# A change to a kernel

A Trainium2 kernel in Tile for eight cores. Each change is traced through the code before it is run; then its result is given, and at the end why.

## The inputs

From the reference program:

~~~python
D_MODEL = 1024
BATCH = 1
SEQ = 512
DEPTH = 2
GRID_W = 64
CTX_LEN = 256
D_MIX = D_MODEL
N_GROUPS_MIX = 4
GROUP_W = D_MIX // N_GROUPS_MIX
D_FF = 4 * D_MODEL
NORM_EPS = 1e-6
GN_EPS = 1e-5
CONV_K = 31
CONV_NORM_GROUPS = 4
RW_HEAD = 64
RW_HEADS = GROUP_W // RW_HEAD
RW_DECAY_LORA = 64
RW_A_LORA = 64
RW_GATE_LORA = 128
RW_LNX_EPS = 64e-5
POOL_WINDOWS = (2, 4, 8, 16)
POOL_CH = GROUP_W // len(POOL_WINDOWS)
MLA_HEADS = 4
MLA_NOPE = 64
MLA_ROPE = 32
MLA_V = 64
MLA_Q_RANK = 256
MLA_KV_RANK = 128
ROPE_BASE = 10000.0
Q_BLOCK = 128
N_CONV_IN = 2 * GROUP_W
N_POOL_IN = GROUP_W
N_Q_IN = MLA_Q_RANK
N_RW_IN = 3 * GROUP_W + RW_GATE_LORA + 2 * RW_DECAY_LORA + 2 * RW_A_LORA
N_KV_IN = MLA_KV_RANK + MLA_ROPE
OFF_POOL = N_CONV_IN
OFF_Q = OFF_POOL + N_POOL_IN
OFF_RW = OFF_Q + N_Q_IN
OFF_KV = OFF_RW + N_RW_IN
P_IN = OFF_KV + N_KV_IN
RW_R = 0
RW_K = GROUP_W
RW_V = 2 * GROUP_W
RW_G = 3 * GROUP_W
RW_W = RW_G + RW_GATE_LORA
RW_A = RW_W + 2 * RW_DECAY_LORA
~~~

The reference program's inputs, by name, type and shape, before any split over the cores:

~~~text
x: bfloat16 [1, 512, 1024]
c: bfloat16 [1, 1024]
ctx: bfloat16 [1, 256, 1024]
c_ctx: bfloat16 [1024]
ada_w: bfloat16 [2, 1024, 6144]
ada_b: bfloat16 [2, 6144]
norm1_g: bfloat16 [2, 1024]
norm2_g: bfloat16 [2, 1024]
w_in: bfloat16 [2, 1024, 2336]
w_out: bfloat16 [2, 1024, 1024]
conv_dw: bfloat16 [2, 31, 256]
conv_db: bfloat16 [2, 256]
conv_gn_g: bfloat16 [2, 256]
conv_gn_b: bfloat16 [2, 256]
conv_pw: bfloat16 [2, 256, 256]
pool_w: bfloat16 [2, 4, 64, 64]
pool_scale: bfloat16 [2, 256]
rw_mu_prev: bfloat16 [2, 1152]
rw_mu_next: bfloat16 [2, 1152]
rw_w0: bfloat16 [2, 2, 256]
rw_w2: bfloat16 [2, 2, 64, 256]
rw_a0: bfloat16 [2, 2, 256]
rw_a2: bfloat16 [2, 2, 64, 256]
rw_g2: bfloat16 [2, 128, 256]
rw_kk: bfloat16 [2, 256]
rw_ka: bfloat16 [2, 256]
rw_rk: bfloat16 [2, 4, 64]
rw_lnx_g: bfloat16 [2, 256]
rw_lnx_b: bfloat16 [2, 256]
mla_qn_g: bfloat16 [2, 256]
mla_wuq: bfloat16 [2, 256, 384]
mla_kvn_g: bfloat16 [2, 128]
mla_wukv: bfloat16 [2, 128, 512]
mlp_w1: bfloat16 [2, 1024, 4096]
mlp_w2: bfloat16 [2, 4096, 1024]
final_g: bfloat16 [1024]
~~~

## The kernel

This version passes the check below. Parts that the changes do not touch are left out, as marked.

~~~python
import contextlib
import numpy as np
import ml_dtypes
import concourse.bass as bass
from concourse import mybir
F = mybir.ActivationFunctionType
A = mybir.AluOpType
AX = mybir.AxisListType
BF = mybir.dt.bfloat16
F32 = mybir.dt.float32
G8 = [list(range(8))]
ALL8 = ("core_a", "core_b", "hbm")
# ... lines 13 to 70 left out
def kernel(tc, ins, outs):
    nc = tc.nc
    V, S, P, T, DQ = nc.vector, nc.scalar, nc.gpsimd, nc.tensor, nc.sync
# ... lines 74 to 85 left out
    with tc.sbuf_pool(name="sb", bufs=1) as sb, tc.psum_pool(name="pA", bufs=4) as pA, \
# ... lines 87 to 99 left out
        def act(out, in_, f, **k):
            return S.activation(out, in_, f, **k)
# ... lines 102 to 133 left out
        P.dma_start(out=cb[:], in_=cb_d[bass.ds(pid, 1)].rearrange("a p f -> (a p) f"))
        cf = st("cf", [128, 259], F32)
        P.dma_start(out=cf[:], in_=cf_d[bass.ds(pid, 1)].rearrange("a p f -> (a p) f"))
# ... lines 137 to 162 left out
        pb3 = st("pb3", [128, 3, 771])
        P.memset(pb3[:, :, 0:1], 0.0)
        P.memset(pb3[:, :, 257:258], 0.0)
        P.memset(pb3[:, :, 770:771], 0.0)
# ... lines 167 to 197 left out
        def load_in(l, dep=None, part=0):
            if part != 2:
                W = {}
# ... lines 201 to 203 left out
            else:
                W = W0
# ... lines 206 to 222 left out
        act(sth[:], p0[:, 0:16], F.Tanh, scale=0.5)
        sraw = st("sraw", [128, 16], F32)
        W0 = load_in(0, None, 1)
# ... lines 226 to 230 left out
        next(lp)
# ... lines 232 to 260 left out
        def load_out(l, W, dep):
            W["out"] = st("w_out", [128, 8, 1024])
            wo = ins["w_out"][l].rearrange("(k p) c -> p k c", p=128)
            for k in range(0, 8, 2):
                later(dep, W["out"][:, k:k + 2, :], wo[:, k:k + 2, :])
        def load_mlp(l, W, dep):
            W["w1"] = st("w1", [128, 8, 512])
            w1 = ins["mlp_w1"][l].rearrange("(k p) c -> p k c", p=128)
            W["w2"] = st("w2", [128, 4, 1024])
            w2 = ins["mlp_w2"][l].rearrange("(k p) c -> p k c", p=128)
            for k in range(2):
                later(dep, W["w1"][:, 4 * k:4 * k + 4, :], w1[:, 4 * k:4 * k + 4, :])
            for k in range(2):
                later(dep, W["w2"][:, 2 * k:2 * k + 2, :], w2[:, 2 * k:2 * k + 2, :])
        mines = {}
        def ada(l):
            if l == 0:
                aw = aw0
            else:
                aw = aw1["t"]
            p = pb()
            for m in range(6):
                if m == 4:
                    yield
                for k in range(8):
                    mm(p[:, 4 * m:4 * m + 4], aw[:, k, 128 * m:128 * m + 128], svec[:, :, k], start=(k == 0), stop=(k == 7))
            mine = st("mod_mine", [128, 6, 2], F32)
            pv = p[:, 0:24].rearrange("p (m s) -> p m s", s=4)
            tt(mine[:], pv[:, :, 0:2], bc(parA[:, l, 16:22], 2, 2), A.add)
            mines[l] = tt(mine[:], mine[:], pv[:, :, 2:4], A.add)
            mod = st(f"mod{l}", [128, 8, 6, 2], F32)
            exchange([(mod[:], mine[:], dict(repeat="R p m s -> S p R m s"))])
            yield
            m6 = mod[:].rearrange("p r m s -> p (r m) s").rearrange("p (j k) s -> p j k s", k=8)
            gm = st(f"gm{l}", [128, 2, 8, 2], F32)
            for i, (j, r) in enumerate(((1, 0), (4, 8))):
                stt(gm[:, i], m6[:, j], 1.0, bc(parA[:, l, r:r + 8], 2, 2), A.add, A.mult)
            return m6, gm
# ... lines 299 to 302 left out
        def rms_rep(n, pool=pa, a=0):
            sq = st("sq", [128, 8, 96])
            act(sq[:, :, 0:n], x[:, :, a:a + n], F.Square)
# ... lines 306 to 352 left out
        def layer(l, W, m6, gm, hooks):
# ... lines 354 to 369 left out
            hooks["start"](mk_dgs)
# ... lines 371 to 373 left out
            hooks["normed"](hlast, mk_dgs)
# ... lines 375 to 388 left out
            with tc.manual_schedule(engines=MAN):
# ... lines 390 to 403 left out
                exchange([(pb3[:, m, a:b].rearrange("p (R t) -> p R t", R=8), src[:, m, :, c:d], dict(rearrange="R p S t -> S p R t"))
# ... lines 405 to 416 left out
            act(scr[:], pq[0:96, 0:256], F.Square, accum_out=ss2[:, 0:1])
            scr2 = st("scr2", [96, 128], tag="sqk")
            act(scr2[:], pq[0:96, 256:384], F.Square, accum_out=ss2[:, 1:2])
# ... lines 420 to 439 left out
            def kv_thread():
# ... lines 441 to 469 left out
                exchange([(ckv[:], QN[:, 2], dict(repeat="R p a t -> S p R a t")),
                          (krT[:], krm[:], dict(repeat="R p t -> S p R t")),
                          (ckt[:], ctm[:], dict(repeat="R p t -> S p R t"))])
                kv["t"] = QN, ckv, ckt, krT
            def own_thread():
                tcg = st("tcg", [128, 192], F32)
                act(tcg[:], p3_[:, 192:384], F.Tanh, scale=0.5)
# ... lines 477 to 483 left out
                exchange([(Eall[:, 1:9], own[:], dict(repeat="R p f t -> S p R f t"))])
            def groupnorm(src_ps, eps, nm):
# ... lines 486 to 495 left out
                xc = st(nm + "xc", [96, 256], F32, tag=dict(cg_="sq", rg_="Z0")[nm])
# ... lines 497 to 507 left out
            def pool_thread():
# ... lines 509 to 526 left out
                tt(s8[:, 0:NB, 4:59], s4[:, 1, 0:NB, 2:57], s4[:, 1, 0:NB, 6:61], A.add, eng=P)
                P.tensor_copy(win[0:64, 0, 0:NB], s2[0:64, 0, 0:NB, 15:47])
                P.tensor_copy(win[64:128, 0, 0:NB], s4[64:128, 0, 0:NB, 15:47])
                P.tensor_copy(win[0:64, 1, 0:NB], s8[0:64, 0:NB, 15:47])
                tt(win[64:128, 1, 0:NB], s8[64:128, 0:NB, 11:43], s8[64:128, 0:NB, 19:51], A.add, eng=P)
                yield
                dl = st("dl", [128, 2, 3, 32])
                ypl = st("ypl", [128, 2, 96])
                for a in range(2):
                    iv = invc[:, a, 0:NT].rearrange("p (b t) -> p b t", t=32)
                    tt(win[:, a, 0:NB], win[:, a, 0:NB], iv, A.mult, eng=P)
                    tt(dl[:, a, 0:NB], win[:, a, 0:NB], up[:, a, 0:NB, 15:47], A.subtract, eng=P)
                yield
                pp = pa()
                for a in range(2):
                    mm(pp[:, 96 * a:96 * a + NT], W["poolw"][:, a, :], dl[:, a, 0:NB].rearrange("p b t -> p (b t)"))
                for a in range(2):
                    act(ypl[:, a, 0:NT], pp[:, 96 * a:96 * a + NT], F.Copy, scale=par[:, 68 + a:69 + a])
                yd["ypl"] = ypl
                yield
                cg = st("cg", [128, 1], F32)
                tt(cg[:], muc(3, 0), muc(3, 1), A.add)
                ts(cg[:], cg[:], -1.0, 1.0, A.mult, A.add)
                zg = st("zg", [128, 3, 32], F32)
                ts(zg[:, 0:NB], pgs[:, 0:NB, 15:47], cg[:], None, A.mult)
                stt(zg[:, 0:NB], pgs[:, 0:NB, 14:46], muc(3, 0), zg[:, 0:NB], A.mult, A.add)
                stt(zg[:, 0:NB], pgs[:, 0:NB, 16:48], muc(3, 1), zg[:, 0:NB], A.mult, A.add)
                tg = st("tg", [128, 96], F32)
                act(tg[:, 0:NT], zg[:, 0:NB].rearrange("p b t -> p (b t)"), F.Tanh, scale=0.5)
                yield
                sgt = st("sgt", [128, 96])
                ts(sgt[:, 0:NT], tg[:, 0:NT], 0.5, 0.5, A.mult, A.add)
                yield
                pgt = pa()
                for a in range(2):
                    mm(pgt[:, 96 * a:96 * a + NT], W["g2"][:, 128 * a:128 * a + 128], sgt[:, 0:NT])
                gate = st("gate", [128, 2, 96])
                S.copy(gate[:, :, 0:NT], pgt[:, 0:192].rearrange("p (h t) -> p h t", t=96)[:, :, 0:NT])
                yd["gate"] = gate
            def conv_thread():
                cv = st("cv", [128, 2, 96])
                pcv = pc()
                for a in range(2):
                    for j in range(31):
                        for q in QS:
                            mm(pcv[q, 96 * a:96 * a + NT], hooks["cvd"][q, 2 * j + a, :], uc[q, a, 0:NB, j:j + 32], start=(j == 0), stop=(j == 30))
                        if j % 6 == 5:
                            yield
                for a in range(2):
                    act(cv[:, a, 0:NT], pcv[:, 96 * a:96 * a + NT], F.Identity, scale=0.5, bias=par[:, 62 + a:63 + a])
                yd["cv"] = True
                yield
                pt = pa(BF)
                for a in range(2):
                    tr(pt[0:NT, 128 * a:128 * a + 128], cv[:, a, 0:NT], ident[:])
                yield
                xh = yield from groupnorm(pt[0:NT, 0:256], 1e-5, "cg_")
                yield
                pt2 = pa(BF)
                for a in range(2):
                    tr(pt2[:, 96 * a:96 * a + NT], xh[0:NT, 128 * a:128 * a + 128], ident[0:NT, 0:NT])
                gh = st("gh", [128, 4], F32)
                ts(gh[:], par[:, 64:68], 0.5, None, A.mult)
                yield
                zc = st("zc", [128, 2, 96], F32)
                tcv = st("tcv", [128, 2, 96], F32)
# ... lines 593 to 600 stand in the diff
                for m in range(2):
                    pcv = pa()
                    for a in range(2):
                        mm(pcv[:, 0:NT], W["pw"][:, a, 128 * m:128 * m + 128], scv[:, a, 0:NT], start=(a == 0), stop=(a == 1))
                    S.copy(ycv[:, m, 0:NT], pcv[:, 0:NT])
                yd["ycv"] = ycv
            def att_thread():
                QN, ckv, ckt, krT = kv["t"]
                sc = 96.0 ** -0.5
                wq4 = W["wuq"][:].rearrange("p k (h c) -> p k h c", h=4)
                wkv4 = W["wukv"][:].rearrange("p (h two v) -> p h two v", h=4, two=2)
                pt = pb(BF)
                for hh in range(4):
                    o = 64 * (hh % 2)
                    tr(pt[o:o + 64, 128 * (hh // 2):128 * (hh // 2) + 128], wkv4[:, hh, 0, :], ident[:])
                wukT = st("wukT", [128, 2, 128])
                S.copy(wukT[:].rearrange("p a c -> p (a c)"), pt[:, 0:256])
                def hilo(dst, ps, direct=False):
                    if direct:
                        S.copy(dst[0], ps)
                        tt(dst[1], ps, dst[0], A.subtract)
                        return
                    f = st("hlf", [128, 2, 96], F32, tag="tcg")
                    S.copy(f[:, :, 0:NT], ps)
                    S.copy(dst[0], f[:, :, 0:NT])
                    tt(dst[1], f[:, :, 0:NT], dst[0], A.subtract, eng=P)
                yield
                pqn = pb()
                for hh in range(4):
                    o = 64 * (hh % 2)
                    n_ = 0
                    for k in range(2):
                        for a in range(2):
                            mm(pqn[o:o + 64, 96 * (hh // 2):96 * (hh // 2) + NT], wq4[:, k, hh, 0:64], QN[:, k, a, 0:NT], start=(n_ == 0), stop=(n_ == 3))
                            n_ += 1
                qn2 = st("qn2", [128, 2, 2, 96])
                hilo((qn2[:, 0, :, 0:NT], qn2[:, 1, :, 0:NT]), pqn[:, 0:192].rearrange("p (a t) -> p a t", t=96)[:, :, 0:NT], True)
                yield
                qab = st("qab", [128, 2, 4, 96])
                for e in range(2):
                    if e:
                        yield
                    pqa = pb()
                    q = slice(64 * e, 64 * e + 64)
                    for hp in range(2):
                        for a in range(2):
                            mm(pqa[:, 96 * hp:96 * hp + NT], wukT[q, hp, :], qn2[q, a, hp, 0:NT], start=(a == 0), stop=(a == 1))
                    qd = qab[:].rearrange("p a (hp e) t -> p a hp e t", e=2)
                    hilo((qd[:, 0, :, e, 0:NT], qd[:, 1, :, e, 0:NT]), pqa[:, 0:192].rearrange("p (a t) -> p a t", t=96)[:, :, 0:NT])
                yield
                pqr = pb()
                n_ = 0
                for k in range(2):
                    for a in range(2):
                        mm(pqr[0:NT, 0:128], QN[:, k, a, 0:NT], wq4[:, k, :, 64:96], start=(n_ == 0), stop=(n_ == 3))
                        n_ += 1
                qrf = st("qrf", [96, 4, 32], F32)
                qrs = st("qrs", [96, 4, 32], F32, tag="sq")
                S.copy(qrs[0:NT], pqr[0:NT, 0:128].rearrange("p (h c) -> p h c", h=4))
                rope(qrf[0:NT], qrs[0:NT], 4, NT, "qr", P)
                qst = st("qst", [96, 4, 3, 32])
                stack(qst[0:NT], qrf[0:NT], 1, P)
                yield
                pt = pb(BF)
                for hh in range(4):
                    tr(pt[0:96, 96 * hh:96 * hh + NT], qst[0:NT, hh].rearrange("p a c -> p (a c)"), ident[0:NT, 0:NT])
# ... lines 667 to 673 left out
                def softmax(parts, name, pr):
# ... lines 675 to 682 left out
                    for i, (ps, d) in enumerate(parts):
                        act(d, ps.rearrange("p (r t) -> p r t", r=d.shape[1]), F.Exp, scale=sc, bias=mx[:, 2:3], accum_out=sm[:, i:i + 1])
# ... lines 685 to 698 left out
                def out_rows(pool, c, n, inv, put):
# ... lines 700 to 707 left out
                    act(yt[:, c, :], po[:, 0:64], F.Copy, scale=inv)
# ... lines 709 to 744 left out
                threads["h0"] = pair(0, pb, pb)
                threads["h1"] = pair(1, pc, pc)
                if l == 0:
                    threads["hc"] = context(pb)
            def runs(r, g, o, n):
                if o + 128 * n <= 771:
                    return pb3[r, g, o:o + 128 * n].rearrange("q (i u) -> q i u", u=128)[:, :, 0:64]
                return pb3[r, g, o - 64:o - 64 + 128 * n].rearrange("q (i u) -> q i u", u=128)[:, :, 64:128]
# ... lines 753 to 755 left out
                    for t in range(3):
                        for p in range(2):
                            for r in range(2):
                                mm(z[r][QS[p], 64 * i0:64 * i0 + 64 * n], dgs[g][QS[r], t, :], runs(QS[r], g, o + 64 * p + t, n), start=(t == 0), stop=(t == 2))
                return z
            lo = slice(64, 128)
            DM, DC = 0, 0
            wsrc = hooks["wsrc"]
            SVf = st("SVf", [128, 12, 64])
            SVb = st("SVb", [128, 12, 64])
            BV = st("BV", [128, 12, 64])
            v = lambda t: t[lo, 0:384].rearrange("p (i t) -> p i t", t=64)
            par2 = lambda t, p: t[lo].rearrange("v (i p) t -> v i p t", p=2)[:, :, p, :]
            v3 = lambda t: t[:].rearrange("p (i t) -> p i t", t=64)
            p3 = lambda t: t[:, 0:384].rearrange("p (i t) -> p i t", t=64)
            rkb = st("rkb", [128, 64])
            ts(rkb[:], hdc(3).broadcast_to([128, 64]), 1.0, None, A.mult)
            a0h = st("a0h", [128, 1], F32)
            ts(a0h[:], hdc(2), 0.5, None, A.mult)
            hka = st("hka", [128, 2], F32)
            ts(hka[:, 0:1], hdc(1), -1.0, 1.0, A.mult, A.add)
            def value_thread():
                for p in range(2):
                    pv_ = pc()
                    for i in range(6):
                        c = 2 * i + p
                        o = (0 if c < 4 else 1) + 64 * c
                        for t in range(3):
                            mm(pv_[lo, 64 * i:64 * i + 64], pb3[:, 2, o + t:o + t + 64], dgs[2][:, t, :], start=(t == 0), stop=(t == 2))
                    S.copy(par2(SVf, p), v(pv_))
                    yield
                S.copy(SVb[lo], SVf[lo])
                for p in range(2):
                    pe = pc()
                    for i in range(6):
                        mm(pe[0:64, i:i + 1], lw[QS[p], i, :], ones_c[QS[p], :])
                    act(EC[:, :, p], pe[0:64, 0:6], F.Exp)
                ECv = EC[:].rearrange("v i p -> v (i p)")
                ts(ECf[:], ECv, dsel[0:64, 0:1], None, A.mult)
                ts(ECb[:], ECv, dsel[0:64, 1:2], None, A.mult)
                yield
                for p in range(2):
                    pk = pc()
                    for i in range(6):
                        mm(pk[lo, 64 * i:64 * i + 64], BK[QS[p], i, 1, :], Rt[QS[p], i, :])
                    tt(par2(base, p)[:, :, 0:64], v(pk), bc(mINC[lo], 1, 6), A.mult)
                    yield
                    pbn = pc()
                    for i in range(6):
                        mm(pbn[lo, 64 * i:64 * i + 64], rkd[QS[p], 64 * i:64 * i + 64], rkb[QS[p], :])
                    tt(par2(BV, p), v(pbn), par2(SVf, p), A.mult)
                    yield
                    pk = pc()
                    for i in range(6):
                        mm(pk[lo, 64 * i:64 * i + 64], BK[QS[p], i, 1, :], I2[QS[p], :])
                    S.copy(par2(base, p)[:, :, 64:128], v(pk))
                    S.copy(base[0:64].rearrange("v (i p) t -> v i p t", p=2)[:, :, p, 0:64], Rt[QS[p]])
                    yield
                for c0 in (0, 6):
                    pbv = pc()
                    for c in range(c0, c0 + 6):
                        mm(pbv[0:64, 64 * (c - c0):64 * (c - c0) + 64], BV[lo, c, :], I2[lo, :])
                    S.copy(YB[:, 1, c0:c0 + 6, :].rearrange("p c t -> p (c t)"), pbv[0:64, 0:384])
                    yield
            EC = st("EC", [64, 6, 2], F32)
            ECf = st("ECf", [64, 12], F32)
# ... lines 822 to 829 stand in the diff
                for _ in range(n):
                    if next(threads[nm], 0) == 0:
                        return
            fill("kv", 2)
            fill("own")
            zw, za = shift2(0)
            fill("kv")
            th = st("th", [128, 384])
            act(th[:], zw[:, 0:384], F.Tanh)
            zal = st("zal", [128, 384])
            V.tensor_copy(zal[:], za[:, 0:384])
            zr, zk = shift2(1)
            zks = st("zks", [128, 384])
            S.copy(zks[:], zk[:, 0:384])
            fill("kv")
            pw_ = pa()
            mm(pw_[:, 0:384], ones_r[:], bc(W["w0"], 1, 6), start=True, stop=False)
            for i in range(6):
                for q in QS:
                    mm(pw_[q, 64 * i:64 * i + 64], th[q, 64 * i:64 * i + 64], W["w2d"][q], start=False, stop=True)
            pal = pa()
            for q in QS:
                mm(pal[q, 0:384], W["a2d"][q], zal[q, :])
            sg = st("sgw", [128, 384])
            act(sg[:], pw_[:, 0:384], F.Tanh, scale=0.5)
            kkr = st("kkr", [128, 384])
            ts(kkr[:], zks[:], hdc(0), None, A.mult)
            sqk = st("sqk", [128, 384])
            tt(sqk[:], kkr[:], kkr[:], A.mult)
            tha = st("tha", [128, 384])
            act(tha[:], pal[:, 0:384], F.Tanh, scale=0.5, bias=a0h[:])
            zrs = st("zrs", [128, 384], tag="Uo")
            S.copy(zrs[:], zr[:, 0:384])
            lw = st("lw", [128, 6, 64])
            ts(lw[:].rearrange("p i k -> p (i k)"), sg[:], -CDEC, -CDEC, A.mult, A.add)
            ssk = pa()
            for i in range(6):
                for q in QS:
                    mm(ssk[q, i:i + 1], sqk[q, 64 * i:64 * i + 64], ones_c[q, :])
            Eis = st("Eis", [128, 6, 128])
            Ein = st("Ein", [128, 6, 64])
            for hh in range(2):
                pl = pa()
                for i in range(3):
                    for q in QS:
                        mm(pl[q, 128 * i:128 * i + 128], lw[q, 3 * hh + i, :], TRI[q, :])
                plv = pl[:, 0:384].rearrange("p (i c) -> p i c", c=128)
                act(Ein[:, 3 * hh:3 * hh + 3, :], plv[:, :, 0:64], F.Exp, scale=-1.0)
                act(Eis[:, 3 * hh:3 * hh + 3, :], plv, F.Exp)
            D2 = st("D2", [128, 6], F32)
            ts(D2[:], ssk[:, 0:6], 1e-24, None, A.max)
            V.reciprocal(D2[:], D2[:])
            dD = st("dD", [128, 6, 64])
            tt(dD[:], bc(I2, 1, 6), bc(D2[:], 2, 64), A.mult)
            fill("kv", 2)
            pD = pa()
            for q in QS:
                mm(pD[q, 0:384], ones64[q, :], dD[q].rearrange("p i t -> p (i t)"))
            av = st("av", [128, 384], tag="sgw")
            ts(av[:], tha[:], 0.5, 0.5, A.mult, A.add)
            uv = st("uv", [128, 384], tag="th")
            ts(uv[:], av[:], hdc(1), hka[:, 0:1], A.mult, A.add)
            kd = st("kd", [128, 384])
            tt(kd[:], zks[:], uv[:], A.mult)
            t1 = st("t1", [128, 384], tag="zal")
            tt(t1[:], kkr[:], av[:], A.mult)
            fill("att", 1)
            kkn = st("kkn", [128, 384])
            tt(kkn[:], kkr[:], pD[:, 0:384], A.mult)
            AR = st("AR", [128, 6, 2, 64])
            BK = st("BK", [128, 6, 2, 64])
            At = AR[:, :, 0, :]
            Rt = AR[:, :, 1, :]
            rkd = st("rkd", [128, 384])
            tt(rkd[:], zrs[:], kd[:], A.mult, eng=P)
            fill("own")
            def warm(ps, n):
                for _ in range(n):
                    mm(ps[:, 0:512], ident[:], wsrc[:, 0:512])
            def mmp(d, lhsT, rhs, i0=0, n=6):
                ps = pa()
                w = rhs(0, QS[0]).shape[-1]
                warm(ps, d)
                for i in range(i0, i0 + n):
                    for q in QS:
                        first = mm(ps[q, w * (i - i0):w * (i - i0) + w], lhsT(i, q), rhs(i, q))
                if d < 0:
                    hooks["gathered"](first)
                return ps[:, 0:w * n].rearrange("p (i t) -> p i t", t=w)
            sel = lambda t: (lambda i, q: t[q, i, :])
            flat2 = lambda t: (lambda i, q: t[q, i].rearrange("p a t -> p (a t)"))
            Q = st("Q0", [128, 6, 64])
            U = st("U0", [128, 6, 64])
            Uo = st("Uo", [128, 6, 64])
            AA = st("AA", [128, 6, 128])
            Z = st("Z0", [128, 6, 128])
            M1 = st("M1", [128, 6, 64])
            pus, pvs = [], []
            for hh in range(2):
                sl = slice(3 * hh, 3 * hh + 3)
                tt(BK[:, sl, 0, :], v3(t1)[:, sl], Ein[:, sl], A.mult)
                tt(At[:, sl], v3(kkn)[:, sl], Eis[:, sl, 64:128], A.mult)
                tt(BK[:, sl, 1, :], v3(kd)[:, sl], Ein[:, sl], A.mult)
                tt(Rt[:, sl], v3(zrs)[:, sl], Eis[:, sl, 0:64], A.mult)
                pvs.append(mmp(hh - 1, lambda i, q: AR[q, i, 0, :], flat2(BK), 3 * hh, 3))
                pus.append(mmp(0, lambda i, q: BK[q, i, 0, :], flat2(AR), 3 * hh, 3))
            zraw = st("zraw", [128, 6, 128], tag="Z1")
            for hh in range(2):
                sl = slice(3 * hh, 3 * hh + 3)
                tt(Q[:, sl, :], pvs[hh][:, :, 0:64], bc(mQA[:, 0:64], 1, 3), A.mult)
                tt(U[:, sl, :], pus[hh][:, :, 0:64], bc(mUR[:, 0:64], 1, 3), A.mult)
                S.copy(AA[:, sl, 64:128], pvs[hh][:, :, 64:128])
                S.copy(zraw[:, sl, :], pus[hh])
# ... lines 943 to 950 stand in the diff
                    tt(t[:], ps, add[:], A.add)
                elif eng is S:
                    S.copy(t[:], ps)
                else:
                    V.tensor_copy(t[:], ps)
                return t
            def zstep(lhsT, Zi, name, neg=False):
                Zn = st(name, [128, 6, 128], tag=dict(Z2="Z0").get(name, name))
                for hh in range(2):
                    sl = slice(3 * hh, 3 * hh + 3)
                    pz = mmp(DM if hh == 0 else 0, sel(lhsT), sel(Zi), 3 * hh, 3)
                    if neg:
                        stt(Zn[:, sl, :], Zi[:, sl, :], -1.0, pz, A.mult, A.subtract)
                    else:
                        tt(Zn[:, sl, :], pz, Zi[:, sl, :], A.add)
                return Zn
            pu, pv = mmp(DM, sel(Q), sel(U)), mmp(0, sel(U), sel(Q))
            U2, Q2 = ev("U2", pu, S), ev("Q2", pv, V)
            fill("val")
            fill("att")
            pT = pc(BF)
            for i in range(6):
                for q in QS:
                    tr(pT[q, 64 * i:64 * i + 64], BK[q, i, 0, :], ident[q, q])
                    tr(pT[q, 384 + 64 * i:448 + 64 * i], AR[q, i, 0, :], ident[q, q])
            pu, pv = mmp(DM, sel(Q2), sel(U2)), mmp(0, sel(U2), sel(M1))
            U4, M2 = ev("U4", pu, S), ev("M2", pv, V, M1)
            S.copy(Z[:, :, 64:128], pT[:, 0:384].rearrange("p (i t) -> p i t", t=64))
            S.copy(AA[:, :, 0:64], pT[:, 384:768].rearrange("p (i t) -> p i t", t=64))
            fill("val")
            M3 = ev("M3", mmp(DM, sel(U4), sel(M2)), V, M2)
            fill("val")
            fill("att")
            pn, pnt = mmp(DM, sel(M3), sel(Uo)), mmp(0, sel(Uo), sel(M3))
            N, NT_ = ev("N1", pn, S), ev("NT1", pnt, V)
            Z1 = st("Z1", [128, 6, 128])
            for hh in range(2):
                pz = mmp(0, sel(M3), sel(Z), 3 * hh, 3)
                (S.copy if hh else V.tensor_copy)(Z1[:, 3 * hh:3 * hh + 3, :], pz)
            fill("val")
            fill("att")
            pn, pnt = mmp(DM, sel(NT_), sel(N)), mmp(0, sel(N), sel(NT_))
            N2, NT2 = ev("N2", pn, S), ev("NT2", pnt, S)
            Z2 = zstep(NT_, Z1, "Z2")
            fill("val")
# ... lines 996 to 1007 stand in the diff
            for g in range(2):
                pws = [pb(), pb()] if g else [pa(), pa()]
                for ii in range(3):
                    for p in range(2):
                        mm(pws[p][:, 128 * ii:128 * ii + 128], ident[:], base[:, 6 * g + 2 * ii + p, :], start=(ii == 0), stop=False)
                pwg.append(pws)
            for g in range(2):
                pws = pwg[g]
                for ii in range(3):
                    for p in range(2):
# ... lines 1018 to 1025 stand in the diff
            begun = set()
            FILL = [("val", "conv"), ("val", "att"), ("h0",), ("h0",), ("h0",), ("h0", "pool"), ("h0", "conv"), ("h0", "conv", "pool"), ("h0", "conv"), ("h0", "conv", "pool"), ()]
            def y_part(c, lhsT, rhs):
                b = c // 6
                mm(pys[b][0:64, 64 * (c % 6):64 * (c % 6) + 64], lhsT, rhs, start=(b not in begun), stop=True)
                begun.add(b)
            for n in range(12):
                cf_, cb_ = of[n], ob[n]
                if n < 11:
                    pf, pbk = pa(), pa()
                    warm(pf, DC)
                    mm(pf[0:64, 0:64], Wt[:, cf_, 64:128], SVf[:, cf_, :])
                    ts(SVf[0:64, of[n + 1], :], pf[0:64, 0:64], ECf[:, cf_:cf_ + 1], None, A.mult)
                    mm(pbk[0:64, 0:64], Wt[:, cb_, 64:128], SVb[:, cb_, :])
                    act(SVb[0:64, ob[n + 1], :], pbk[0:64, 0:64], F.Copy, scale=ECb[:, cb_:cb_ + 1])
                y_part(cf_, SVf[:, cf_, :], Wt[:, cf_, 0:64])
                y_part(cb_, SVb[0:64, cb_, :], Wt[0:64, cb_, 0:64])
                if n < 11:
                    for nm in FILL[n]:
                        fill(nm)
            S.copy(YB[:, 0, 0:6, :].rearrange("p c t -> p (c t)"), pys[0][0:64, 0:384])
            V.tensor_copy(YB[:, 0, 6:12, :].rearrange("p c t -> p (c t)"), pys[1][0:64, 0:384])
            def rwkv_out_thread():
                yrp = pa()
                for hh in range(4):
                    for d in range(2):
                        first = mm(yrp[0:NT, 64 * hh:64 * hh + 64], YR[:, 2 * hh + d, 0, 0:NT], I2[0:64, :], start=(d == 0), stop=(d == 1))
                hooks["turned"](first)
                xhr = yield from groupnorm(yrp[0:NT, 0:256], 64e-5, "rg_")
                yield
                pbs = pa()
                for hh in range(4):
                    for d in range(2):
                        mm(pbs[64 * (hh % 2):64 * (hh % 2) + 64, 96 * (hh // 2):96 * (hh // 2) + NT], I2[0:64, :], YR[:, 2 * hh + d, 1, 0:NT], start=(d == 0), stop=(d == 1))
                yrt = st("yrt", [128, 2, 96], F32)
                for a in range(2):
                    act(yrt[:, a, 0:NT], pbs[:, 96 * a:96 * a + NT], F.Identity, bias=par[:, 75 + a:76 + a])
                yield
                pt = pa(BF)
                for a in range(2):
                    tr(pt[:, 96 * a:96 * a + NT], xhr[0:NT, 128 * a:128 * a + 128], ident[0:NT, 0:NT])
                yield
                yrw = st("yrw", [128, 2, 96])
                for a in range(2):
                    stt(yrt[:, a, 0:NT], pt[:, 96 * a:96 * a + NT], par[:, 73 + a:74 + a], yrt[:, a, 0:NT], A.mult, A.add)
                tt(yrw[:, :, 0:NT], yrt[:, :, 0:NT], yd["gate"][:, :, 0:NT], A.mult)
                yd["yrw"] = yrw
            YR = st("YR", [64, 8, 2, 96])
            prs = [(YR[:, :, a, 0:64], YB[:, a, 4:12, :], dict(rearrange="R v S t -> S v R t")) for a in range(2)]
            if l == 0:
                prs += [(YR[:, :, a, 64:96], YB[:, a, 0:4, :].rearrange("v c (u t) -> v (c u) t", t=32),
                         dict(rearrange="R v S t -> S v R t")) for a in range(2)]
            exchange(prs)
            mper = 4
            pos = []
            def out_part(po, m0, parts, first):
                for m in range(m0, m0 + mper):
                    for k, src in parts:
                        mm(po[:, NT * (m - m0):NT * (m - m0) + NT], W["out"][:, k, 128 * m:128 * m + 128], src[:, k % 2, 0:NT],
                           start=(first and m == m0 and k == 0), stop=(k == 3))
            def out_thread():
                for nm in ("pool", "conv"):
                    fill(nm, 40)
                for i in range(8 // mper):
                    pos.append(pb())
                for i in range(8 // mper):
                    out_part(pos[i], mper * i, [(k, yd[("ycv", "", "ypl")[k // 2]]) for k in (0, 1, 4, 5)], True)
                    yield
                for nm in ("h0", "h1", "hc"):
                    if nm in threads:
                        fill(nm, 40)
                for i in range(8 // mper):
# ... lines 1098 to 1105 stand in the diff
                    while not yd.get("cv"):
                        fill("conv")
                elif nm in threads:
                    fill(nm)
            fill("rwo", 9)
            fill("out", 9)
            yrw = yd["yrw"]
            rt = st("rtmp", [128, 8, 96], F32, tag="hid")
            for i, po in enumerate(pos):
                out_part(po, mper * i, ((2, yrw), (3, yrw)), False)
                hooks["res"] = resid(po[:, 0:mper * NT].rearrange("p (m t) -> p m t", t=NT), mper * i, mper, 0, [sg for sg in SEG if sg[1] < NT], m6, 2, rt, V if i else P)
            ms_.__exit__(None, None, None)
            PCS = [[(1, 64, 96)], [(0, 0, 64)]] if l == 0 else [[(0, 0, 32)], [(0, 32, 64)]]
            OFF = [pc[0][1] for pc in PCS]
            HTS = [pc[0][2] - pc[0][1] for pc in PCS]
            h2 = [st(f"h2_{c}", [128, 8, HTS[c]], tag=("kkn", "zks")[c] if HTS[c] < 64 else "Wt") for c in range(2)]
            bases = [0, HTS[0], HTS[0] + HTS[1]]
            blk = [hflat[:, 64 * bases[c]:64 * bases[c + 1]].rearrange("p (r k t) -> p r k t", r=8, k=8) for c in range(2)]
            def h2at(a, b):
                c = OFF.index(a)
                return h2[c][:, :, 0:b - a]
            with tc.collective(replica_groups=G8, shared_outs=blk, sems=2) as cc:
                def send(c):
                    cc.remote_dma_broadcast_einops(blk[c], h2[c][:], remote_sem=cc.sems[c], repeat="R p k t -> S p R k t")
                n2last = norm_mod(h2at, PCS, gm[:, 1], m6, 3, NT, send)
                for c in range(2):
                    cc.wait_inc(cc.sems[c], 16, acquire=[blk[c]])
            hooks["normed2"](n2last)
            hid = st("hid", [128, 4, 8 * NT])
            for c in range(2):
                NC = 8 * HTS[c]
                for m in range(4):
                    ph = pa()
                    for k in range(8):
                        first = mm(ph[:, 0:NC], W["w1"][:, k, 128 * m:128 * m + 128], blk[c][:, :, k, :], start=(k == 0), stop=(k == 7))
                        if c == m == k == 0:
                            hooks["gathered2"](first)
                    rl = sb.tile([128, 512], BF, name="rl", tag="pr", bufs=2)
                    act(rl[:, 0:NC], ph[:, 0:NC], F.Relu)
                    tt(hid[:, m, 8 * bases[c]:8 * bases[c + 1]], rl[:, 0:NC], rl[:, 0:NC], A.mult)
            mo = st("mo", [128, 6144], tag="big2")
            mov = [mo[:, 64 * bases[c]:64 * bases[c + 1]].rearrange("p (r m t) -> p r m t", r=8, m=8) for c in range(2)]
            with tc.collective(replica_groups=G8, shared_outs=blk, sems=2) as cc:
                for c in (1, 0):
                    NC = 8 * HTS[c]
                    for m in range(8):
                        ph = pa()
                        for k in range(4):
                            mm(ph[:, 0:NC], W["w2"][:, k, 128 * m:128 * m + 128], hid[:, k, 8 * bases[c]:8 * bases[c + 1]], start=(k == 0), stop=(k == 3))
                        dst = mov[c][:, :, m, :]
                        src = ph[:, 0:NC].rearrange("p (r t) -> p r t", r=8)
                        if m % 2:
                            S.copy(dst, src)
                        else:
                            V.tensor_copy(dst, src)
                    cc.remote_dma_broadcast_einops(blk[c], mov[c], remote_sem=cc.sems[c], rearrange="R p S m t -> S p R m t")
                for c in (1, 0):
                    cc.wait_inc(cc.sems[c], 16, acquire=[blk[c]])
            rt = st("rtmp", [128, 8, 96], F32, tag="hid")
            for c in (1, 0):
                NC = 8 * HTS[c]
                pr = pb()
                for r in range(8):
                    mm(pr[:, 0:NC], ident[:], blk[c][:, r], start=(r == 0), stop=(r == 7))
                hooks["end"] = resid(pr[:, 0:NC].rearrange("p (m t) -> p m t", m=8), 0, 8, OFF[c], PCS[c], m6, 5, rt)
        def finish_ada(g):
            while True:
                try:
                    next(g)
                except StopIteration as e:
                    return e.value
        ada0 = ada(0)
        next(ada0)
        parA = st("parA", [128, 2, 32], F32)
        p0 = pa(BF)
        for l in range(2):
            tr(p0[:, 32 * l:32 * l + 32], RA[:, l, :], ident[0:32, 0:32])
        V.tensor_copy(identf[:], ident[:])
        V.tensor_copy(parA[:].rearrange("p l c -> p (l c)"), p0[:, 0:64])
        next(ada0)
        x = st("x", [128, 8, 96], F32)
        p0 = pa(BF)
        for k in range(8):
            tr(p0[:, 96 * k:96 * k + 96], xin[:, 128 * k:128 * k + 128], ident[0:96, 0:96])
        xfirst = V.tensor_copy(x[:].rearrange("p k t -> p (k t)"), p0[:, 0:768])
        m60, gm0 = finish_ada(ada0)
        load_in(0, mines[0], 2)
        SW["w2d"] = st("w2d", [128, 2, 64])
        SW["a2d"] = st("a2d", [128, 2, 64])
        for h in range(2):
            DQ.dma_start(out=SW["w2d"][64 * h:64 * h + 64], in_=ins["rw_w2"][:, 0].rearrange("l p c -> p l c"))
            DQ.dma_start(out=SW["a2d"][64 * h:64 * h + 64], in_=ins["rw_a2"][:, 0].rearrange("l p c -> p l c"))
        SW["w0"] = st("w0", [1, 2, 64])
        DQ.dma_start(out=SW["w0"][:], in_=ins["rw_w0"][:, 0].unsqueeze(0))
        for nm in ("w2d", "a2d", "w0", "poolw"):
            W0[nm] = SW[nm][:, 0]
        load_cp(0, W0)
        load_mix(0, W0, None)
        aw1, nx, cvds = {}, {}, {}
        def start0(mk):
            def one():
                V.memset(SW["poolw"][:], 0.0)
                V.tensor_copy(base[0:64, :, 64:128], bc(I2[0:64], 1, 12))
                next(lp)
            def two():
                next(lp)
                mk(0)
            gaps.extend((one, two))
        def normed0(inst, mk):
            mk(1)
            mk(2)
            next(lp)
            ms0.__exit__(None, None, None)
            load_poolw()
            with tc.issue_after(inst.ins):
                hk0["cvd"] = conv_diags(0, V)
        def normed1(inst, mk):
# ... lines 1223 to 1251 stand in the diff
        hk1["prev"] = hk0["end"]
        with tc.issue_after(hk0["res"].ins):
            mod1 = finish_ada(nx["ada"])
        layer(1, nx["W"], *mod1, hk1)
        R = rms_rep(64)
        xo = st("xo", [128, 8, 64], tag="h")
        xr = st("xr", [128, 8, 96], F32, tag="YB")
        tt(xr[:, :, 0:64], x[:, :, 0:64], bc(R[:, 0:64], 1, 8), A.mult)
        for k in range(8):
            ts(xo[:, k, :], xr[:, k, 0:64], pars[:, 0, 77 + k:78 + k], None, A.mult)
        pt = pa(BF)
        for k in range(8):
            tr(pt[0:64, 128 * k:128 * k + 128], xo[:, k, :], ident[:])
        om = st("om", [64, 1024], tag="ckt")
        V.tensor_copy(om[:], pt[0:64, 0:1024])
        oall = st("oall", [64, 8, 1024], tag="w_out")
        exchange([(oall[:], om[:], dict(repeat="R p f -> S p R f"))])
        DQ.dma_start(out=outs[0][0].rearrange("(r p) f -> p r f", p=64), in_=oall[:])
~~~

## The check

Each version is built for the chip and then run in the instruction-level simulator with its race detector on. The run must end, and the outputs must be finite and agree with the reference within bounds. A version can fail by a data race, a semaphore race, a deadlock, NaN or inf, wrong values, a read of memory that it has not written, or a refusal by the build. The simulator fills memory that was never written with NaN and refuses most reads of bytes that still belong to an earlier tile. Tile gives a tile its slot at its first write; tiles of one tag take their slots in the order in which the code first writes them, while other ready work may be reordered; a deadlock over slots is found when the kernel is built. The race detector takes semaphore waits and drains, with what follows from them, as order. Queue order serves between TensorE's matmuls and transposes, except in the row-tile case below; on another engine it does not order a compute instruction's write after an earlier compute instruction's read, whatever the distance. It also counts as data races, when nothing orders them, two engines on one PSUM bank and 32-partition quadrant, reads included; two matmuls from different row tiles of one tiling mode into one bank and quadrant; and two Pool instructions in which different Q7 cores both read or both write the same 16 partitions, the cores being counted from each operand's start partition. A wait on an engine's compute instruction covers its earlier compute instructions. Most reads of SBUF or PSUM bytes last written under another tensor's name are refused, padding included.

## Change 1, to the kernel above

~~~diff
--- before.py
+++ after.py
@@ -593,8 +593,9 @@
                 scv = st("scv", [128, 2, 96])
                 for a in range(2):
                     o = pt2[:, 96 * a:96 * a + NT]
+                    act(tcv[:, a, 0:NT], o, F.Tanh, scale=gh[:, a:a + 1], bias=gh[:, 2 + a:3 + a])
                     ts(zc[:, a, 0:NT], o, gh[:, a:a + 1], gh[:, 2 + a:3 + a], A.mult, A.add)
-                    act(tcv[:, a, 0:NT], o, F.Tanh, scale=gh[:, a:a + 1], bias=gh[:, 2 + a:3 + a])
+                for a in range(2):
                     stt(scv[:, a, 0:NT], tcv[:, a, 0:NT], 1.0, zc[:, a, 0:NT], A.add, A.mult)
                 yield
                 ycv = st("ycv", [128, 2, 96])
@@ -822,8 +823,6 @@
             ECb = st("ECb", [64, 12], F32)
             YB = st("YB", [64, 2, 12, 64])
             threads = dict(kv=kv_thread(), own=own_thread(), pool=pool_thread(), conv=conv_thread(), att=att_thread(), val=value_thread())
-            if hooks["mixed"]:
-                threads["ada"] = hooks["mixed"]()
             def fill(nm, n=1):
                 if nm not in threads:
                     return
@@ -943,8 +942,8 @@
             tt(M1[:], Q[:], bc(I2, 1, 6), A.add)
             tt(Uo[:], zraw[:, :, 0:64], bc(mUo, 1, 6), A.mult, eng=P)
             tt(Z[:, :, 0:64], zraw[:, :, 64:128], bc(mINC, 1, 6), A.mult, eng=P)
+            fill("pool")
             tt(AA[:, :, 64:128], AA[:, :, 64:128], bc(mQA[:, 64:128], 1, 6), A.mult, eng=P)
-            fill("pool")
             def ev(name, ps, eng, add=None):
                 t = st(name, [128, 6, 64], tag=dict(N1="U0", NT1="Q0", N2="U2", NT2="Q2", NT4="U4", M2="tha", M3="kkr").get(name, name))
                 if add is not None:
@@ -996,12 +995,15 @@
             fill("att")
             NT4 = ev("NT4", mmp(DM, sel(N2), sel(NT2)), S)
             fill("val")
+            fill("conv")
             Z3 = zstep(NT2, Z2, "Z1")
             fill("val")
-            fill("ada")
+            fill("conv")
+            P.memset(SVf[0:64, 0, :], 0.0)
+            P.memset(SVb[0:64, 3, :], 0.0)
             Z = zstep(NT4, Z3, "Z2", neg=True)
-            fill("val", 2)
-            fill("conv")
+            fill("val")
+            fill("conv", 2)
             Wt = st("Wt", [128, 12, 128])
             Wv = Wt[:].rearrange("q (g i p) t -> q g i p t", p=2, g=2)
             pwg = []
@@ -1018,8 +1020,6 @@
                         mm(pws[p][:, 128 * ii:128 * ii + 128], AA[QS[p], 3 * g + ii, :], Z[QS[p], 3 * g + ii, :], start=False, stop=True)
                 V.tensor_copy(Wv[:, g, :, 0, :], pws[0][:, 0:384].rearrange("q (i t) -> q i t", t=128))
                 S.copy(Wv[:, g, :, 1, :], pws[1][:, 0:384].rearrange("q (i t) -> q i t", t=128))
-            P.memset(SVf[0:64, 0, :], 0.0)
-            P.memset(SVb[0:64, 3, :], 0.0)
             of = list(range(12))
             ob = [3, 2, 1, 0] + list(range(11, 3, -1))
             pys = [pa(), pa()]
@@ -1098,8 +1098,8 @@
                     out_part(pos[i], mper * i, [(k, yd["yat"]) for k in (6, 7)], False)
                 yield
             threads["out"] = out_thread()
-            ORDER = """h0 h1 h1 conv* hc h1 pool h1 pool conv h1 hc conv h1 h1 hc pool rwo conv h0 h1 rwo h0 hc conv h1 rwo conv hc h0 rwo h1 conv rwo hc
-                h1 h0 hc out h1 out rwo hc out"""
+            ORDER = """h0 h1 h1 conv* h1 hc pool rwo h1 pool conv hc conv h1 rwo h1 hc pool conv rwo h0 h1 hc conv h1 rwo conv hc h0 rwo h1 conv
+                hc h1 h0 hc out h1 out hc out"""
             threads["rwo"] = rwkv_out_thread()
             for nm in ORDER.split():
                 if nm == "conv*":
@@ -1223,29 +1223,27 @@
             for g in range(3):
                 mk(g)
         def gathered0(inst):
+            load_out(0, W0, inst)
+            load_mlp(0, W0, inst)
             aw1["t"] = st("ada_w", [128, 8, 768], tag="big2")
             src = ins["ada_w"][1].rearrange("(k p) c -> p k c", p=128)
             for m in range(3):
                 later(inst, aw1["t"][:, :, 256 * m:256 * m + 256], src[:, :, 256 * m:256 * m + 256])
-            load_out(0, W0, inst)
-            load_mlp(0, W0, inst)
         def turned0(inst):
             nx["W"] = load_in(1, inst)
             for nm in ("w2d", "a2d", "w0", "poolw"):
                 nx["W"][nm] = SW[nm][:, 1]
-        def mixed0():
-            nx["ada"] = ada(1)
-            next(nx["ada"])
-            next(nx["ada"])
-            yield
         def gathered2_0(inst):
             load_mix(1, nx["W"], inst)
             load_out(1, nx["W"], inst)
         def normed2_0(inst):
+            nx["ada"] = ada(1)
+            next(nx["ada"])
+            next(nx["ada"])
             with tc.issue_after(inst.ins):
                 hk1["cvd"] = conv_diags(1, V)
-        hk0 = dict(turned=turned0, prev=xfirst, wsrc=pb3[:].rearrange("p a t -> p (a t)"), normed2=normed2_0, normed=normed0, start=start0, gathered=gathered0, mixed=mixed0, gathered2=gathered2_0)
-        hk1 = dict(turned=lambda i: None, normed2=lambda i: None, normed=normed1, start=lambda mk: None, gathered=lambda i: load_mlp(1, nx["W"], i), mixed=None, gathered2=lambda i: None)
+        hk0 = dict(turned=turned0, prev=xfirst, wsrc=pb3[:].rearrange("p a t -> p (a t)"), normed2=normed2_0, normed=normed0, start=start0, gathered=gathered0, gathered2=gathered2_0)
+        hk1 = dict(turned=lambda i: None, normed2=lambda i: None, normed=normed1, start=lambda mk: None, gathered=lambda i: load_mlp(1, nx["W"], i), gathered2=lambda i: None)
         layer(0, W0, m60, gm0, hk0)
         load_cp(1, nx["W"])
         hk1["wsrc"] = hk0["wsrc"]
~~~

### Trace

1. The hunks, in order.
 - 593: the Tanh moves before the `ts` on `pt2`, and `stt` gets its own loop. Touches `zc`, `tcv`, `scv`.
 - 822: thread `ada` is removed.
 - 943: `fill("pool")` moves before the Pool multiply of `AA[:, :, 64:128]`.
 - 996: adds `fill("conv")` twice and moves the two memsets of `SVf`/`SVb` up. `fill("val", 2)` becomes `fill("val")`, and `fill("conv")` becomes `fill("conv", 2)`. `fill("ada")` goes.
 - 1018: the memsets leave their old place.
 - 1098: `ORDER` is rearranged, with `rwo` earlier.
 - 1223: the `ada_w` load (tag `big2`) goes after `load_out`/`load_mlp`. `ada(1)` moves from `mixed0` to `normed2_0`, and the `mixed` keys go.

2. Hunk 593. For each `a`, `act` writes `tcv[:, a]` and `ts` writes `zc[:, a]`, both before `stt` reads them. ScalarE and VectorE both read the bank of `pt2`. Tile serialises two engines on one bank, so the swap only reverses their order. `gh` is written one segment earlier. Closed.

3. Hunk 822. Does anything still use `ada` or `mixed`? `fill` returns for an absent name, and `fill("ada")` is removed. The printed `FILL` and `ORDER` do not name it. Closed as far as the printed lines go.

4. Hunk 943. The Pool multiply reads `AA[:, :, 64:128]`, written by `S.copy(AA[:, sl, 64:128], ...)`. The pool thread's printed lines touch `win`, `s8`, `dl`, not `AA`. `AA` is next read in the `pws` matmuls, much later. Closed.

5. Hunk 996, memsets. `SVf[0:64, 0, :]` and `SVb[0:64, 3, :]` lie on partitions 0-63. The value thread writes `par2(SVf, p)` and `SVb[lo]`, partitions 64-127. The scan starts with `of[0]` = 0 and `ob[0]` = 3, the memset chunks. Moving the memsets up overwrites nothing. Closed.

6. Hunk 996, `conv`. Segments of `conv_thread`: yields at j = 5, 11, 17, 23, 29 for each `a`, ten in all, and the eleventh segment sets `yd["cv"]`. Before: 1 fill, then FILL entries 0, 6, 7, 8, 9, making 6. After: 1 + 1 + 2 + 5 = 9. Nine is below eleven, so `conv*` still reaches `cv`. `pcv = pc()` is now held while more value segments call `pc()`. The old order also opened `pcv` before value segments 10 and 11, so a second slot exists. The later value segments take one `pc` tile at a time. Closed.

7. Hunk 996, `val`. How many segments does `value_thread` have, and which ones must precede the `pws` matmuls?
 - 1, 2: `SVf` for p = 0, 1.
 - 3: `SVb`, `EC`, `ECf`, `ECb`.
 - 4, 5, 6 (p = 0): `base[lo]` columns 0:64; `BV`; `base[lo]` columns 64:128 together with `S.copy(base[0:64]...[:, :, p, 0:64], Rt[QS[p]])`.
 - 7, 8, 9 (p = 1): the same three for odd chunks.
 - 10, 11: `YB[:, 1, c0:c0 + 6]` for `c0` = 0 and 6.

 The fills before `Wt`, in code order, are:
 - after `U2, Q2`: 1
 - after the copy to `AA[:, :, 0:64]`: 2
 - after `M3`: 3
 - after `N, NT_` and `Z1`: 4
 - after `Z2`: 5
 - after `NT4`: 6
 - after `Z3`: 7
 - after `Z`: two before the change (9), one after it (8).

 The old count ends exactly with segment 9, the last writer of `base`. The new count stops after segment 8.

8. What reads `base` next? `mm(pws[p][:, 128 * ii:128 * ii + 128], ident[:], base[:, 6 * g + 2 * ii + p, :], ...)`.
 - First trip: g = 0, ii = 0, p = 0 reads chunk 0, complete after segment 6.
 - Next: p = 1 reads chunk 1. Its partitions 64-127, columns 0:64, come from segment 7. Its partitions 0-63, columns 64:128, hold `I2` from `start0`.
 - Its partitions 64-127, columns 64:128, and partitions 0-63, columns 0:64, come only from segment 9, which has not been traced.
 - Last trip: g = 1, ii = 2, p = 1 reads chunk 11, with the same gap.

 Segment 9 now comes at `FILL[0]`, which starts with `val` but is reached only after scan step n = 0, behind every `pws` matmul. Tile follows the traced order, so that write becomes a write after the read and cannot supply it.

9. Does another line write those bytes in layer 0? The printed writers of `base` are the value thread and `V.tensor_copy(base[0:64, :, 64:128], ...)` in `start0`. The allocation of `base` is in lines left out. On the printed lines the odd chunks' two regions are unwritten in layer 0, so they hold NaN. The identity matmul multiplies and sums over all 128 partitions, so a NaN on any partition reaches the whole output column. `Wt` for odd chunks takes it by `S.copy(Wv[:, g, :, 1, :], ...)`, and `Wt` feeds `SVf`, `SVb` and `pys`. If an unseen line did initialise `base`, the result of these matmuls would be finite but wrong.

10. Is the missing segment made up later? The scan gives two more `val` fills: 8 + 2 = 10. `ORDER` has no `val`, and `out_thread`'s printed lines drain only `pool`, `conv`, `h0`, `h1` and `hc`. Segment 11 therefore never runs. `YB[:, 1, 6:12, :]` is never written, yet `exchange(prs)` sends `YB[:, a, 4:12, :]` with a = 1. `rwkv_out_thread` multiplies `YR[:, ..., 1, 0:NT]` into `pbs` and adds it to `yrt`. This is a second fault of the same kind.

11. Hunk 1098. `rwo` needs `yd["gate"]` in its last segment. Its printed yields make that the fourth segment or later, which falls after the third `pool` of `ORDER` in both versions. In `ORDER`, `h0` is filled 4 times instead of 5 before the first `out`, which then takes two `pb` tiles. Whether `h0` still needs `pb` depends on lines 709 to 744, left out. Open, and later than step 8.

12. Hunk 1223. `ada` yields at m = 4 and after its exchange, so two `next` calls and `finish_ada` still match. `ada_w` is read in `normed2_0`, before `mo` takes `big2`. A left-out tile of that tag in between cannot be judged. `mod1` is first needed by layer 1. No fault in the printed lines.

13. Weighing. The lost `fill("val")` is certain on every schedule: `base` for odd chunks is read before its traced write, and half of the second plane of `YB` is never written. The first is met first, in layer 0's `pws` matmuls. The bytes hold the simulator's NaN fill, which spreads through `Wt` and the state scan. The forecast is NaN on the way to the output. The nearest alternative is that it is reported as a read of unwritten memory.

Verdict before the run: it produces NaN or inf (chance of passing: 3 in 100).

### Result

The version read memory that it had not written, or went out of bounds.

~~~text
concourse.bass_interp.WorkerFailure: Worker process crashed during simulation: 1 (exit code 1), 2 (exit code 1), 3 (exit code 1), 4 (exit code 1), 5 (exit code 1), 6 (exit code 1), 7 (exit code 1), 8 (exit code 1)
Worker 1 raised RuntimeError: Attempt to read data for sbuf tensor base_149 (id: 21) accessed memory that's partially uninitialized
(The other workers' errors are in this exception's `raised`, and on stderr.)
~~~

## Trying a fix

Steps 7 to 9 found this fault. The message's `base_149` is `base`, whose odd chunks lack segment 9's bytes at the `pws` matmuls; all eight workers stop there. Restoring `fill("val", 2)` after `Z` supplies segment 9 and lets `FILL` reach segment 11, which also closes step 10.

~~~diff
--- before.py
+++ after.py
@@ -1003,5 +1003,5 @@
             P.memset(SVb[0:64, 3, :], 0.0)
             Z = zstep(NT4, Z3, "Z2", neg=True)
-            fill("val")
+            fill("val", 2)
             fill("conv", 2)
             Wt = st("Wt", [128, 12, 128])
~~~

The value thread again has nine segments traced before the `pws` matmuls and eleven by the end of the scan, so `base` and `YB` are complete. The conv fills, memset move, new `ORDER` and late `ada(1)` stay. The risks lie in left-out lines: `h0` may still need a `pb` slot when `out` takes two, or another `big2` tile may come before `ada(1)` reads its weights. Neither looks likely. Chance of passing: 84 in 100.

The patched version passed the check.

The run confirms that one more `val` segment before the `pws` matmuls ends the failure; the patched version was not run on a chip. It cures the fault and gives up only the postponement of that segment into the scan. By the count, another `fill("val")` anywhere between the one after `Z3` and the `pws` matmuls would also supply segment 9; no such variant was run. The cause says "all eight workers stop there": all eight crashed, but the printed error is worker 1's. The other hunks passed together, not each alone.

## Why change 1 failed

The rule is the checker's: most reads of unwritten memory are refused, a matmul's among them. Tile keeps the traced order of conflicting accesses, so a write traced after the read cannot feed it. Before the change, the second of the two `val` fills protected these lines. A chip would be harmed too (not run): by the code, the matmuls would take whatever those bytes held instead of the two p = 1 terms, giving a wrong `Wt`.

The trace in hindsight. Steps 7 and 8 decided it: the counts 9 against 8, and segment 9 as the last writer of `base`, hold.
The predicted symptom did not. Step 13 is false in "The forecast is NaN on the way to the output": the simulator refused the read itself, so no NaN spread. Step 9's account of NaN passing through the identity matmul into `Wt`, and the verdict built on it, fall with it. Step 13 did name that report as its nearest alternative.
Step 9 left open an unseen initialiser of `base`; the message settles that the read region was not fully written.
Step 10's second fault, 10 fills against 11, never showed in a run, and by the count it is absent from the patched version. That change 1 was built and reached the simulator already settled step 11's doubt about `pb` and step 12's about `big2`, since a deadlock over slots is found when the kernel is built. Steps 4, 6 and 11 relied partly on left-out lines or inferred slots.

To carry over. When a change moves or drops `fill` calls on a generator, count the segments reached before each reader of what they write, and the total against its yields. Where a read meets bytes with no earlier write, expect this simulator in most cases, a matmul's read among them, to stop at that read rather than carry NaN onward.
